# A change to a kernel

A Trainium2 kernel in raw Bass. Each change is traced through the code before it is run; then its result is given, and at the end why.

## The inputs

From the reference program:

~~~python
D_MODEL = 1024
BATCH = 1
SEQ = 512
DEPTH = 1
CHUNK = 64
BAND_CHUNKS = 9
ATTN_HEADS = 8
HEAD_DIM = 64
ATTN_WIDTH = ATTN_HEADS * HEAD_DIM
POOL_WINDOWS = (2, 4, 8, 16)
POOL_GROUPS = len(POOL_WINDOWS)
POOL_WIDTH = D_MODEL // 2
POOL_GROUP_DIM = POOL_WIDTH // POOL_GROUPS
MAX_REL_DIST = 256
N_REL = 2 * MAX_REL_DIST + 1
D_FF = 2816
CONV_WIDTH = 3
N_BRANCH = 2
IN_WIDTH = 3 * ATTN_WIDTH + POOL_WIDTH + N_BRANCH * D_MODEL
EPS = 1e-6
D_MIX = D_MODEL
GDN_HEADS = 4
GDN_DK = 128
GDN_DV = 128
GDN_CHUNK = 64
CONV_K = 4
A_LOG_MIN = 1.0
A_LOG_MAX = 8.0
DIFF_HEADS = 4
DIFF_D = 64
ROPE_THETA = 10000.0
Q_BLOCK = 128
LAMBDA_STD = 0.1
SUBLN_EPS = 1e-5
GDN_QK = GDN_HEADS * GDN_DK
GDN_V = GDN_HEADS * GDN_DV
DIFF_QK = DIFF_HEADS * 2 * DIFF_D
DIFF_V = DIFF_HEADS * 2 * DIFF_D
SPLIT_SIZES = (GDN_QK, GDN_QK, GDN_V, GDN_V, GDN_HEADS, GDN_HEADS,
               DIFF_QK, DIFF_QK, DIFF_V, DIFF_V)
D_IN_PROJ = sum(SPLIT_SIZES)
CONV_CH = 2 * GDN_QK + GDN_V
def setup_inputs(seed=0):
    out = dict(first_inputs(seed))
    for name, value in second_inputs(seed + 1).items():
        if name != "x":
            out[name + "_2"] = value
    return out
def setup_inputs(seed=0):
    import zlib
    import numpy as np
    out = dict(_drawn_inputs(seed))
    spreads = {}
    factors = {'b_gate': 8.0,
     'rel_bias': 4.597,
     'conv_b': 5.731,
     'w_norm_2': 5.555,
     'dt_bias_2': 8.0,
     'gdn_norm_w_2': 8.0,
     'q_norm_w_2': 8.0,
     'k_norm_w_2': 8.0,
     'lambda_q1_2': 6.196,
     'lambda_k1_2': 8.0,
     'subln_w_2': 8.0}
    for name, (base, spread) in spreads.items():
        noise = np.random.default_rng([zlib.crc32(name.encode()), seed]).standard_normal(out[name].shape)
        drawn = base * np.exp(spread * noise) if base else spread * noise
        out[name] = __import__('jax').numpy.asarray(drawn.astype(out[name].dtype))
    for name, factor in factors.items():
        out[name] = (out[name] * factor).astype(out[name].dtype)
    return out
~~~

## The kernel

This version passes the check below. Parts that the changes do not touch are left out, as marked.

~~~python
from contextlib import ExitStack
import concourse.bass as bass
from concourse import mybir
F32 = mybir.dt.float32
F32R = mybir.dt.float32r
ACT = mybir.ActivationFunctionType
ALU = mybir.AluOpType
AXX = mybir.AxisListType.X
P = 128
S = 512
D = 1024
KT = D // P
# ... lines 13 to 61 left out
    def at(self, turn, step):
        return self.sem, turn * self.per + self.place[step]
# ... lines 64 to 67 left out
class Rounds:
# ... lines 69 to 73 left out
    def fill(self, steps):
        while steps > 0 and self.dense:
            if next(self.dense[0], self) is self:
# ... lines 77 to 79 left out
    def __call__(self, steps):
        self.n += 1
        for chains in (self.taps, self.chains):
            for chain in list(chains):
                if next(chain, self) is self:
# ... lines 85 to 88 left out
    def convs_done(self):
        return self.conv_round is not None and self.n >= self.conv_round + 3
# ... lines 91 to 101 left out
def program(nc, ctx, x_in, w_units, w_ba, cols_in, mats_in, rope_in, rows_in, relb_in, window_in,
            wgrp_in, out):
    pe, dv, ac, gp, sp = nc.tensor, nc.vector, nc.scalar, nc.gpsimd, nc.sync
# ... lines 105 to 177 left out
    QG, UU, Wt, Kd, AT, VN, Oa = (
        sb("head_" + n, [P, S]) for n in ("QG", "U", "Wt", "Kd", "AT", "VN", "Oa"))
# ... lines 180 to 190 left out
    St = sb("St", [P, P])
# ... lines 192 to 200 left out
    PS = ctx.enter_context(nc.psum_tensor("PS", [P, 8, S], F32))
# ... lines 202 to 246 left out
    lam_dv = steps("lam_vector", ["prod", "sum", "diff", "lam", "subln", "ba_lo"])
# ... lines 248 to 272 left out
    scan_pe = steps("scan_tensor", [x for c in range(NT) for x in (("w", c), ("kv", c), ("o", c))])
    scan_dv = steps("scan_vector", ["start", *(
# ... lines 275 to 328 left out
    def second_block(rounds_of, first, chains_of, unit_of):
        for a, b in STAGES:
            st = rounds_of(a, b)
            st.scanning = b is not None
            st.dense = [unit_of(st, a, n) for n in ("c0", "c1", "c2", "z0")]
            if b is None:
# ... lines 335 to 340 left out
            while b is not None and not st.scores_done:
                st(PACE_SCORES)
            st.dense += [unit_of(st, a, n) for n in ("Kr", "Qb", "v")]
            while st.dense:
                st(PACE_PREP if b is not None else PACE_FIRST)
            while st.chains:
                st(0)
    def tensor_program():
        parts = (lambda r: Hh[:, r, :], lambda r: Hl[:, r, :])
        def products(n, bank, rhs, ks, first=True, last=True, ready=None, done=True):
# ... lines 351 to 592 left out
            pe.wait_ge(*prep_dv.at(i, "lt"))
            turn_tiles(b6, LT).then_inc(*prep_pe.tick(i, "turned"))
            yield
            yield
            yield
            yield
            for lv in levels:
                size = 1 << lv
                pe.wait_ge(*prep_gp.at(i, ("lm", lv)))
                pe.wait_ge(*prep_dv.at(i, ("t", lv - 1) if lv > 1 else "ti"))
                per_tile(b6, LmT, Ti).then_inc(*prep_pe.tick(i, ("y", lv)))
                yield
                yield
                pe.wait_ge(*prep_ac.at(i, ("y", lv)))
                H = P // 2
                if lv + 1 < N_LEVELS:
                    for t in range(NT):
                        pe.matmul(b7[:, t * H:(t + 1) * H], TiT[:, tok(t)],
                                  blocks(Y[:, tok(t)], size, 0), start=True, stop=True)
                for t in range(NT):
                    ins = pe.matmul(b7[:, 2 * P + t * H:2 * P + (t + 1) * H], Y[:, tok(t)],
                                    blocks(TiT[:, tok(t)], size, 1), start=True, stop=True)
                ins.then_inc(*prep_pe.tick(i, ("t", lv)))
                yield
                yield
            while st.scanning:
                yield
            turn_tiles(b6, CK).then_inc(*prep_pe.tick(i, "kt"))
            pe.wait_ge(*prep_dv.at(i, ("t", N_LEVELS - 1)))
            per_tile(b7, CK, CQ).then_inc(*prep_pe.tick(i, "qk"))
            yield
            yield
            pe.wait_ge(*prep_dv.at(i, "kd"))
            per_tile(b6, TiT, Vb).then_inc(*prep_pe.tick(i, "u"))
            pe.wait_ge(*prep_dv.at(i, "at"))
            per_tile(b7, Kb, TiT).then_inc(*prep_pe.tick(i, "w"))
            yield
        def pair_norms(st, i):
            while st.qk_round is None:
                yield
            bank = PS[:, B_S[0], :]
            pe.wait_ge(*qk_ac.at(i, "Qb"))
            if i:
                pe.wait_ge(*diff_ac.at(i - 1, ("p", NT - 1, 1)))
            for j in range(2):
                for t in range(NT):
                    ins = pe.matmul(bank[:, 8 * j + 2 * t:8 * j + 2 * t + 2], sq[:, j, tok(t)],
                                    mat(K_HALVES)[:, 0:P:HD], start=True, stop=True)
            ins.then_inc(*pair_pe.tick(i, "sums"))
            yield
            yield
            yield
        def scan(st, i):
            bank = PS[:, B_SCAN, :]
            pe.wait_ge(*prep_ac.at(i, "u"))
            pe.wait_ge(*prep_dv.at(i, "wt"))
            pe.wait_ge(*prep_gp.at(i, "qg"))
            for c in range(NT):
                own = tok(c)
                pe.wait_ge(*(scan_dv.at(i, ("o", c - 1)) if c else scan_dv.at(i, "start")))
                pe.matmul(bank[:, 0:P], Wt[:, own], St[:], start=True,
                          stop=True).then_inc(*scan_pe.tick(i, ("w", c)))
                yield
                yield
                pe.wait_ge(*scan_dv.at(i, ("v", c)))
                pe.matmul(bank[:, P:2 * P], Kd[:, own], VN[:, own], start=True,
                          stop=True).then_inc(*scan_pe.tick(i, ("kv", c)))
                pe.matmul(bank[:, 2 * P:3 * P], QG[:, own], St[:], start=True, stop=False)
                pe.matmul(bank[:, 2 * P:3 * P], AT[:, own], VN[:, own], start=False,
                          stop=True).then_inc(*scan_pe.tick(i, ("o", c)))
                yield
                yield
            st.scanning = False
            yield from out_norm(i, Oa, 0, B_SCAN)
        def out_norm(i, o, branch, bank):
            yield from idle(4)
            pe.wait_ge(*onorm_dv[branch].at(i, "scaled"))
            turn_tiles(PS[:, bank, :], o).then_inc(*onorm_pe[branch].tick(i, "turned"))
            yield
        def diff(st, i):
            s0, s1 = PS[:, B_S[0], :], PS[:, B_S[1], :]
            pe.wait_ge(*pair_dv.at(i, "q"))
            for t in range(NT):
                for c in range(2):
                    ins = pe.matmul(s0[c * HD:(c + 1) * HD, tok(t)],
                                    rqk_b[:, 1, t, c:c + 1].to_broadcast([P, HD]), ident[:],
                                    start=True, stop=True)
            ins.then_inc(*diff_pe.tick(i, "k"))
            if i:
                pe.wait_ge(*diff_ac.at(i - 1, ("p", NT - 1, 1)))
            pe.matmul(s1, mat(K_SWAP), Qb[:], start=True, stop=True).then_inc(*diff_pe.tick(i, "qs"))
            pe.wait_ge(*sum_read(G_P2 + 8 * i + UNIT_PLACE["v"]))
            if i:
                pe.wait_ge(*onorm_dv[1].at(i - 1, "out"))
            turn_tiles(PS[:, B_PT, :], Vd).then_inc(*diff_pe.tick(i, "vt"))
            yield
            yield
            pe.wait_ge(*diff_dv.at(i, "k"))
            pe.matmul(s0, mat(K_SWAP), Kr[:], start=True, stop=True).then_inc(*diff_pe.tick(i, "ks"))
            yield from idle(4)
            for n in range(NT + 1):
                qt, q_ = NT - 1 - n, NT - n
                nk = (qt + 1) * P
                if n < NT:
                    for a in range(2):
                        r = slice(HD * a, HD * a + HD)
                        if n:
                            pe.wait_ge(*diff_ac.at(i, ("p", n - 1, a)))
                        elif a == 0:
                            pe.wait_ge(*diff_gp.at(i, ("Kr", "sum")))
                            pe.wait_ge(*diff_dv.at(i, "kr"))
                        pe.matmul(PS[:, B_S[a], 0:nk], Qb[r, tok(qt)], Kr[r, 0:nk], start=True,
                                  stop=True).then_inc(*diff_pe.tick(i, ("s", n, a)))
                if n:
                    pe.wait_ge(*diff_dv.at(i, ("w", n - 1)))
                    pe.wait_ge(*diff_ac.at(i, ("out", n - 2) if n > 1 else "vt"))
                    for kt in range(q_ + 1):
                        ins = pe.transpose(PS[:, B_PT, tok(kt)], Wd[:, tok(kt)], ident[:])
                    ins.then_inc(*diff_pe.tick(i, ("turned", n - 1)))
                yield
                yield
                if n:
                    pe.wait_ge(*diff_ac.at(i, ("turned", n - 1)))
                    for kt in range(q_ + 1):
                        ins = pe.matmul(PS[:, B_PT, 0:P], tmp[:, 0, tok(kt)], Vdt[:, tok(kt)],
                                        start=kt == 0, stop=kt == q_)
                    ins.then_inc(*diff_pe.tick(i, ("out", n - 1)))
                yield
                yield
            st.scores_done = True
            yield from out_norm(i, Od, 1, B_PT)
        def chains_of(st, a, b):
            own = [pair_norms(st, a), prep(st, a)]
            return own + ([scan(st, b), diff(st, b)] if b is not None else [])
        def unit_of(st, a, name):
            j = UNIT_PLACE[name]
            n, g = U_P2 + 8 * a + j, G_P2 + 8 * a + j
            if n == U_P2:
                yield from first_unit(n, g, 2)
            elif n == U_P2 + 1:
                yield from second_unit(n, g, 2)
            else:
                yield from unit_steps(st, name, unit(n, g))
        second_block(lambda a, b: Rounds(), gate_chain, chains_of, unit_of)
        def split_outputs(st):
            for r in OUT_ORDER[:6]:
                st.out_ready.add(r)
                yield
        def projected(st, blocks_, n0, g0):
            for m, (k, r) in enumerate(blocks_):
                n, g, c = n0 + m // KT, g0 + k, m % KT
                begin = m == 0 or blocks_[m - 1][0] != k
                end = m + 1 == len(blocks_) or blocks_[m + 1][0] != k
                bank = group_begins(g) if begin else PS[:, g % 2, :]
                while r not in st.out_ready:
                    yield
                if c == 0:
                    pe.wait_ge(unit_split, n + 1)
                pe.wait_ge(out_lo, OUT_ORDER.index(r) + 1)
                s, w = n % RING, slice(c * P, (c + 1) * P)
                pe.matmul(bank, Wh[:, s, w], Hh[:, r, :], start=begin, stop=False)
                pe.matmul(bank, Wh[:, s, w], Hl[:, r, :], start=False, stop=False)
                ins = pe.matmul(bank, Wl[:, s, w], Hh[:, r, :], start=False, stop=end)
                if c == KT - 1:
                    ins.then_inc(unit_used, 1)
                elif end:
                    ins.then_inc(out_done, 1)
                yield
        st = Rounds()
        st.chains = [scan(st, GH - 1), diff(st, GH - 1), split_outputs(st)]
        st.dense = [projected(st, OUT_EARLY, U_OUT, G_OUT)]
        while st.chains:
            st(PACE_END)
        st.fill(1000)
        st.out_ready |= {GH - 1, 2 * GH - 1}
        drain(projected(st, OUT_LATE, U_OUT + 6, G_OUT + KT))
    def vector_program():
        mult, add, sub = ALU.mult, ALU.add, ALU.subtract
        def split(n):
            if n >= N_UNITS:
                return
            s = n % RING
            dv.wait_ge(unit_rounded, n + 1)
            dv.tensor_tensor(Wl[:, s, :], raw[:, s, :], Wh[:, s, :].bitcast(F32),
                             sub).then_inc(unit_split, 1)
        def unit(n, read):
            split(n + AHEAD)
            yield from idle(KT)
            dv.wait_ge(unit_used, n + 1)
            read()
            yield
        def norm_tile(turn, k, c):
            g = cols[:, c + k:c + k + 1]
# ... lines 786 to 902 left out
        def lambdas():
# ... lines 904 to 910 left out
            dv.tensor_tensor(neg_lam[:], lam[:, 3:4], lam[:, 2:3],
                             sub).then_inc(*lam_dv.tick(0, "diff"))
            dv.wait_ge(*lam_dv.at(0, "diff"))
# ... lines 914 to 970 left out
        def raised(j, n):
            def read():
# ... lines 973 to 976 left out
                if n is not None:
# ... lines 978 to 1034 left out
        def prep(st, i):
# ... lines 1036 to 1079 left out
            yield
            dv.wait_ge(*prep_gp.at(i, "l0"))
            dv.tensor_tensor(tiles(Ti[:]), over_tiles(ident[:]), tiles(Lm[:]),
                             sub).then_inc(*prep_dv.tick(i, "ti"))
            yield
            for lv in levels:
                size = 1 << lv
                yield
                yield
                yield
                dv.wait_ge(*prep_pe.at(i, ("t", lv)))
                if lv + 1 < N_LEVELS:
                    v = blocks(Ti[:], size, 0)
                    dv.tensor_tensor(v, v, b7[:, 0:2 * P].rearrange("p (g b) -> p g b", b=size), sub)
                v = blocks(TiT[:], size, 1)
                dv.tensor_tensor(v, v, b7[:, 2 * P:].rearrange("p (g b) -> p g b", b=size),
                                 sub).then_inc(*prep_dv.tick(i, ("t", lv)))
                yield
            while st.scanning:
                yield
            yield
            if i:
                dv.wait_ge(*scan_pe.at(i - 1, ("o", NT - 1)))
            dv.wait_ge(*prep_pe.at(i, "kt"))
            dv.tensor_tensor(tiles(Kb[:]), tiles(b6), over_cols(beta_eg[:, i, :]), mult)
            dv.tensor_tensor(tiles(Kd[:]), tiles(b6), over_cols(to_end[:, i, :]),
                             mult).then_inc(*prep_dv.tick(i, "kd"))
            dv.wait_ge(*prep_pe.at(i, "qk"))
            dv.tensor_tensor(AT[:], b7, DT[:], mult).then_inc(*prep_dv.tick(i, "at"))
            dv.wait_ge(*prep_gp.at(i, "rq"))
            dv.tensor_scalar(rq_scan[:], rqk[:, NT:], P ** -0.5, None,
                             mult).then_inc(*prep_dv.tick(i, "rq"))
            yield
            yield
            dv.wait_ge(*prep_pe.at(i, "w"))
            dv.tensor_copy(Wt[:], b7).then_inc(*prep_dv.tick(i, "wt"))
        def pair_norms(st, i):
            while st.qk_round is None:
                yield
            yield
            dv.wait_ge(*pair_pe.at(i, "sums"))
            dv.tensor_scalar(rqk_b[:].rearrange("p a t c -> p (a t c)"), PS[:, B_S[0], 0:16],
                             1.0 / HD, EPS, mult, add).then_inc(*pair_dv.tick(i, "ms"))
            yield
            yield
            dv.wait_ge(*pair_gp.at(i, "r"))
            dv.tensor_scalar(rqk_b[:, 0, :, :], rqk_b[:, 0, :, :], HD ** -0.5, None,
                             mult).then_inc(*pair_dv.tick(i, "q"))
        def scan(st, i):
            bank = PS[:, B_SCAN, :]
            dv.memset(St[:], 0.0).then_inc(*scan_dv.tick(i, "start"))
            for c in range(NT):
                own = tok(c)
                yield
                dv.wait_ge(*scan_pe.at(i, ("w", c)))
                dv.tensor_tensor(VN[:, own], UU[:, own], bank[:, 0:P],
                                 sub).then_inc(*scan_dv.tick(i, ("v", c)))
                yield
                yield
                dv.wait_ge(*scan_pe.at(i, ("o", c)))
                if not c:
                    dv.wait_ge(*scan_dv.at(i, "start"))
                dv.scalar_tensor_tensor(
                    out=St[:], in0=St[:], scalar=chunk_decay[:, i, c:c + 1], in1=bank[:, P:2 * P],
                    op0=mult, op1=add).then_inc(*scan_dv.tick(i, ("s", c)))
                dv.tensor_scalar(Oa[:, own], bank[:, 2 * P:3 * P], rq_scan[:, c:c + 1], None,
                                 mult).then_inc(*scan_dv.tick(i, ("o", c)))
                yield
            st.scanning = False
            yield from out_norm(i, Oa, 0, B_SCAN, EPS, col(C_GNORM))
        def out_norm(i, o, branch, bank, eps, weight):
            r, own = r_o[:, branch, :], onorm_dv[branch]
            yield
            dv.wait_ge(*onorm_ac[branch].at(i, "sq"))
            dv.tensor_scalar(r, r, 1.0 / P, eps, mult, add).then_inc(*own.tick(i, "ms"))
            yield
            yield
            dv.wait_ge(*onorm_gp[branch].at(i, "r"))
            dv.tensor_tensor(tiles(o[:]), tiles(o[:]), over_cols(r),
                             mult).then_inc(*own.tick(i, "scaled"))
            yield
            yield
            dv.wait_ge(*onorm_pe[branch].at(i, "turned"))
            dv.wait_ge(z_silu, i + 1)
            dv.scalar_tensor_tensor(out=O[:, i + GH * branch, :], in0=PS[:, bank, :], scalar=weight,
                                    in1=Zs[:, branch, :], op0=mult,
                                    op1=mult).then_inc(*own.tick(i, "out"))
        def diff(st, i):
            s0, s1 = PS[:, B_S[0], :], PS[:, B_S[1], :]
            yield
            dv.wait_ge(*diff_pe.at(i, "k"))
            dv.wait_ge(*qk_ac.at(i, "Kr"))
            dv.tensor_tensor(Kr[:], Kr[:], s0, mult).then_inc(*diff_dv.tick(i, "k"))
            yield
            dv.wait_ge(*diff_pe.at(i, "qs"))
            dv.tensor_tensor(tmp[:, 0, :], s1, rope[:, 1, :], mult).then_inc(*diff_dv.tick(i, "qr"))
            yield
            yield
            dv.wait_ge(*diff_pe.at(i, "ks"))
            dv.tensor_tensor(tmp[:, 1, :], s0, rope[:, 1, :], mult).then_inc(*diff_dv.tick(i, "kr"))
            yield
            yield
            for n in range(NT + 1):
                qt = NT - 1 - n
                nk, b = (qt + 1) * P, 2 * n
                yield
                if n < NT:
                    for a in range(2):
                        diag = PS[:, B_S[a], nk - P:nk]
                        dv.wait_ge(*diff_pe.at(i, ("s", n, a)))
                        dv.tensor_tensor(diag, diag, causal[:],
                                         add).then_inc(*diff_dv.tick(i, ("c", n, a)))
                        dv.wait_ge(*diff_dv.at(i, ("c", n, a)))
                        dv.tensor_reduce(nmax2[:, b + a:b + a + 1], PS[:, B_S[a], 0:nk], AXX, ALU.max,
                                         negate=True).then_inc(*diff_dv.tick(i, ("x", n, a)))
                    dv.wait_ge(*diff_dv.at(i, ("x", n, 1)))
                    dv.tensor_tensor(nmax2[:, b:b + 2], nmax2[:, b:b + 2], rqk_b[:, 0, qt, :],
                                     mult).then_inc(*diff_dv.tick(i, ("x", n)))
                yield
                yield
                if n < NT:
                    dv.wait_ge(*diff_ac.at(i, ("p", n, 1)))
                    dv.reciprocal(rinv2[:, b:b + 2],
                                  rsum2[:, b:b + 2]).then_inc(*diff_dv.tick(i, ("r", n)))
# ... lines 1204 to 1206 left out
                        in1=rsum2[:, b:b + 1], op0=mult,
                        op1=mult).then_inc(*diff_dv.tick(i, ("l", n)))
                    dv.wait_ge(*diff_dv.at(i, ("l", n)))
                    if n:
                        dv.wait_ge(*diff_pe.at(i, ("turned", n - 1)))
                    dv.scalar_tensor_tensor(
                        out=Wd[:, 0:nk], in0=P2[:, 1, 0:nk], scalar=neg_r[:, b:b + 1],
                        in1=P2[:, 0, 0:nk], op0=mult,
                        op1=add).then_inc(*diff_dv.tick(i, ("w", n)))
                yield
            st.scores_done = True
            yield from out_norm(i, Od, 1, B_PT, SUB_EPS, subln[:, 0:1])
        def conv_taps_of(a, j):
            c, y = C3[:, j, :], Yc[:, j % 2, :]
            for m, n in enumerate((2, 1, 0)):
                if m:
                    dv.wait_ge(conv_taps[j], 3 * a + m)
                else:
                    dv.wait_ge(conv_ac, 3 * a + j + 1)
                dv.scalar_tensor_tensor(
                    out=c[:, 3 - n:], in0=y[:, 0:S - 3 + n],
                    scalar=col(C_CONV2 + a * 12 + 4 * j + n), in1=c[:, 3 - n:], op0=mult,
                    op1=add).then_inc(conv_taps[j], 1)
                yield
        def read_of(st, a, name):
            g = G_P2 + 8 * a + UNIT_PLACE[name]
            def conv_read():
                j = int(name[1])
                if j == 2:
                    for chain in st.taps[:1]:
                        drain(chain)
                    dv.wait_ge(conv_taps[0], 3 * (a + 1))
                elif a:
                    dv.wait_ge(*qk_ac.at(a - 1, ("Qb", "Kr")[j]))
                dv.tensor_tensor(Yc[:, j % 2, :], PS[:, g % 2, :], RB[:],
                                 mult).then_inc(bank_read[g % 2], 1)
                st.taps.append(conv_taps_of(a, j))
            def z_read():
                if a:
                    dv.wait_ge(z_silu, a)
                read_scaled(Zr[:, int(name[1]), :], g)
            def qk_read():
                dv.wait_ge(conv_taps[2 if name == "Qb" else 1], 3 * (a + 1))
                read_scaled(Yc[:, 0 if name == "Qb" else 1, :], g)
            def v_read():
                if a:
                    dv.wait_ge(*diff_pe.at(a - 1, "vt"))
                read_scaled(Vd[:], g)
            return {"c": conv_read, "z": z_read, "K": qk_read, "Q": qk_read, "v": v_read}[name[0]]
        def unit_of(st, a, name):
            n = U_P2 + 8 * a + UNIT_PLACE[name]
            if n == U_P2:
                yield from first_unit(n, 2, post_tile(M2, 1, C_NORM2))
            elif n == U_P2 + 1:
                yield from second_unit(n, 2, read_of(st, a, "c0"), read_of(st, a, "c1"))
            else:
                yield from unit_steps(st, name, unit(n, read_of(st, a, name)))
        def chains_of(st, a, b):
            own = [pair_norms(st, a), prep(st, a)]
            return own + ([scan(st, b), diff(st, b)] if b is not None else [])
        second_block(lambda a, b: Rounds(), gate_chain, chains_of, unit_of)
        def split_output(m):
            r = OUT_ORDER[m]
            dv.wait_ge(out_hi, m + 1)
            dv.tensor_tensor(Hl[:, r, :], O[:, r, :], Hh[:, r, :].bitcast(F32),
                             sub).then_inc(out_lo, 1)
        def split_outputs(st):
            for m in range(6):
                split_output(m)
                st.out_ready.add(OUT_ORDER[m])
                yield
        def projected(st, blocks_, n0, g0):
            done = len([m for m in range(len(OUT_EARLY)) if last_ends(OUT_EARLY, m)[0]
                        and not last_ends(OUT_EARLY, m)[1]]) if n0 > U_OUT else 0
            for m, (k, r) in enumerate(blocks_):
                n, g = n0 + m // KT, g0 + k
                if m % KT == 0:
                    split(n + AHEAD)
                while r not in st.out_ready:
                    yield
                end, whole = last_ends(blocks_, m)
                if end:
                    done += not whole
                    if whole:
                        dv.wait_ge(unit_used, n + 1)
                    else:
                        dv.wait_ge(out_done, done)
                    dv.tensor_tensor(X[:, k, :], X[:, k, :], PS[:, g % 2, :],
                                     add).then_inc(bank_read[g % 2], 1)
                yield
        st = Rounds()
        st.chains = [scan(st, GH - 1), diff(st, GH - 1), split_outputs(st)]
        st.dense = [projected(st, OUT_EARLY, U_OUT, G_OUT)]
        while st.chains:
            st(PACE_END)
        st.fill(1000)
        st.out_ready |= {GH - 1, 2 * GH - 1}
        split_output(6)
        split_output(7)
        drain(projected(st, OUT_LATE, U_OUT + 6, G_OUT + KT))
    def scalar_program():
        def round_unit(n):
            if n >= N_UNITS:
                return
            s = n % RING
            ac.wait_ge(landed[s], 16 * (n // RING + 1))
            if n >= RING:
                ac.wait_ge(unit_used, n - RING + 1)
            ac.activation(Wh[:, s, :], raw[:, s, :], ACT.Copy).then_inc(unit_rounded, 1)
        def unit(n, behind=None):
            round_unit(n + AHEAD)
            yield from idle(KT)
            if behind:
                behind()
            yield
        def norm_tile(turn, k, c):
            ac.activation(Hh[:, k, :], X[:, k, :], ACT.Copy,
                          scale=col(c + k)).then_inc(*norm_ac.tick(turn, ("hh", k)))
            if k >= 2:
# ... lines 1326 to 1481 left out
        def prep(st, i):
# ... lines 1483 to 1524 left out
            if i:
                ac.wait_ge(*scan_dv.at(i - 1, ("o", NT - 1)))
            ac.activation(UU[:], b6, ACT.Copy).then_inc(*prep_ac.tick(i, "u"))
        def pair_norms(st, i):
            while st.qk_round is None:
                yield
            yield from idle(3)
        def scan(st, i):
            yield from idle(4 * NT)
            st.scanning = False
            yield from out_norm(i, Oa, VN, 0, scan_dv.at(i, ("o", NT - 1)))
# ... lines 1536 to 1542 left out
        def diff(st, i):
            yield
            ac.wait_ge(*diff_pe.at(i, "vt"))
            ac.activation(Vdt[:], PS[:, B_PT, :], ACT.Copy).then_inc(*diff_ac.tick(i, "vt"))
            yield
            yield from idle(4)
            for n in range(NT + 1):
                qt, q_ = NT - 1 - n, NT - n
                nk, b = (qt + 1) * P, 2 * n
                yield
                if n:
                    ac.wait_ge(*diff_pe.at(i, ("turned", n - 1)))
                    if n > 1:
                        ac.wait_ge(*diff_pe.at(i, ("out", n - 2)))
                    else:
                        ac.wait_ge(*diff_gp.at(i, ("Kr", "sum")))
                    ac.activation(tmp[:, 0, 0:(q_ + 1) * P], PS[:, B_PT, 0:(q_ + 1) * P],
                                  ACT.Copy).then_inc(*diff_ac.tick(i, ("turned", n - 1)))
                yield
                if n < NT:
                    ac.wait_ge(*diff_dv.at(i, ("x", n)))
                    if n:
                        ac.wait_ge(*diff_dv.at(i, ("w", n - 1)))
                    for a in range(2):
                        ac.activation(
                            P2[:, a, 0:nk], PS[:, B_S[a], 0:nk], ACT.Exp, bias=nmax2[:, b + a:b + a + 1],
                            scale=rqk_b[:, 0, qt, a:a + 1],
                            accum_out=rsum2[:, b + a:b + a + 1]).then_inc(*diff_ac.tick(i, ("p", n, a)))
                yield
                if n:
                    m = 2 * (n - 1)
                    ac.wait_ge(*diff_pe.at(i, ("out", n - 1)))
                    ac.activation(Od[:, tok(q_)], PS[:, B_PT, 0:P], ACT.Copy,
                                  scale=rinv2[:, m:m + 1]).then_inc(*diff_ac.tick(i, ("out", n - 1)))
                yield
            st.scores_done = True
            yield from out_norm(i, Od, Wd, 1, diff_ac.at(i, ("out", NT - 1)))
        def read_of(st, a, name):
            g = G_P2 + 8 * a + UNIT_PLACE[name]
            def first_tap_of():
                j = int(name[1])
                ac.wait_ge(*sum_read(g))
                if a:
                    ac.wait_ge(*prep_pe.at(a - 1, "w"))
                    ac.wait_ge(*prep_gp.at(a - 1, "qg"))
                ac.activation(C3[:, j, :], Yc[:, j % 2, :], ACT.Identity, bias=0.0,
                              scale=col(C_CONV2 + a * 12 + 4 * j + 3)).then_inc(conv_ac, 1)
            def weighted():
                dst, j, c = (Qb, 0, C_QNORM) if name == "Qb" else (Kr, 1, C_KNORM)
                ac.wait_ge(*sum_read(g))
                if a:
                    ac.wait_ge(*diff_pe.at(a - 1, ("s", NT - 1, 1)))
                ac.wait_ge(*prep_pe.at(a, "sums"))
                ac.activation(dst[:], Yc[:, j, :], ACT.Copy, scale=col(c))
                ac.activation(sq[:, j, :], Yc[:, j, :], ACT.Square).then_inc(*qk_ac.tick(a, name))
            return {"c": first_tap_of, "K": weighted, "Q": weighted}.get(name[0])
        def unit_of(st, a, name):
            n = U_P2 + 8 * a + UNIT_PLACE[name]
            if n == U_P2:
                yield from first_unit(n, post_tile(1, C_NORM2))
            elif n == U_P2 + 1:
                round_unit(n + AHEAD)
                yield from idle(KT)
                read_of(st, a, "c0")()
                read_of(st, a, "c1")()
                yield
            else:
                yield from unit_steps(st, name, unit(n, read_of(st, a, name)))
        def chains_of(st, a, b):
            own = [pair_norms(st, a), prep(st, a)]
            return own + ([scan(st, b), diff(st, b)] if b is not None else [])
        second_block(lambda a, b: Rounds(), gate_chain, chains_of, unit_of)
        def split_output(m):
            r = OUT_ORDER[m]
            ac.wait_ge(*onorm_dv[r // GH].at(r % GH, "out"))
            ac.activation(Hh[:, r, :], O[:, r, :], ACT.Copy).then_inc(out_hi, 1)
        def split_outputs(st):
            for m in range(6):
                if m == 0:
                    ac.wait_ge(unit_used, U_OUT)
                split_output(m)
                st.out_ready.add(OUT_ORDER[m])
                yield
        def projected(st, blocks_, n0, g0, final=False):
            for m, (k, r) in enumerate(blocks_):
                n, g = n0 + m // KT, g0 + k
                if m % KT == 0:
                    round_unit(n + AHEAD)
                while r not in st.out_ready:
                    yield
                if final and last_ends(blocks_, m)[0]:
                    ac.wait_ge(*sum_read(g))
                    ac.dma_start(out[:, k, :], X[:, k, :]).then_inc(stored, 16)
                yield
        st = Rounds()
        silu_gates(GH - 1)
        st.chains = [scan(st, GH - 1), diff(st, GH - 1), split_outputs(st)]
        st.dense = [projected(st, OUT_EARLY, U_OUT, G_OUT)]
        while st.chains:
            st(PACE_END)
        st.fill(1000)
        st.out_ready |= {GH - 1, 2 * GH - 1}
        split_output(6)
        split_output(7)
        drain(projected(st, OUT_LATE, U_OUT + 6, G_OUT + KT, final=True))
        ac.wait_ge(stored, 16 * KT)
    def gpsimd_program():
        mult, add, power = ALU.mult, ALU.add, ALU.pow
        def norm_factors(turn):
            gp.wait_ge(*norm_dv.at(turn, "ms"))
            gp.tensor_tensor(rstd[:], rstd[:], half[:, 0:NT],
                             power).then_inc(*norm_gp.tick(turn, "rstd"))
        def squares_added(turn):
            base = turn * (KT + 1)
            if turn == 0:
                gp.wait_ge(*mix_dv.at(N_MIX - 1, "lo"))
            else:
                gp.wait_ge(up_lo, FT)
            gp.memset(ssum[:], 0.0).then_inc(square_added, 1)
            for k in range(KT):
                gp.wait_ge(square_done, turn * KT + k + 1)
                gp.wait_ge(square_added, base + k + 1)
                gp.tensor_tensor(ssum[:], ssum[:], sq[:, k % 2, :], add).then_inc(square_added, 1)
        def post_norm(turn, M):
            gp.wait_ge(*post_dv.at(turn, "ms"))
            gp.tensor_tensor(rstd[:], rstd[:], half[:, 0:NT],
                             power).then_inc(*post_gp.tick(turn, "rstd"))
            gp.wait_ge(*post_ac.at(turn, "rb"))
            for k in range(KT):
                if SHARE[k]:
# ... lines 1673 to 1701 left out
        def prep(st, i):
# ... lines 1703 to 1730 left out
                if lv + 1 < N_LEVELS:
                    gp.wait_ge(*prep_pe.at(i, ("y", lv)))
                    level_mask(lv + 1)
                yield
                yield
                yield
            while st.scanning:
                yield
            yield
            gp.wait_ge(*prep_pe.at(i, "qk"))
            if i:
                gp.wait_ge(*scan_pe.at(i - 1, ("o", NT - 1)))
            gp.tensor_tensor(QG[:], CQ, EG[:], mult).then_inc(*prep_gp.tick(i, "qg"))
            yield
            yield
        def pair_norms(st, i):
            while st.qk_round is None:
                yield
            yield from idle(2)
            gp.wait_ge(*pair_dv.at(i, "ms"))
            r2 = rqk_b[:].rearrange("p a t c -> p (a t c)")
            gp.tensor_tensor(r2, r2, half[:, 0:16], power).then_inc(*pair_gp.tick(i, "r"))
            yield
        def scan(st, i):
            yield from idle(4 * NT)
            st.scanning = False
            yield from out_norm(i, 0)
        def out_norm(i, branch):
            r = r_o[:, branch, :]
            yield
            yield
            gp.wait_ge(*onorm_dv[branch].at(i, "ms"))
            gp.tensor_tensor(r, r, half[:, 0:NT], power).then_inc(*onorm_gp[branch].tick(i, "r"))
            yield from idle(3)
        def diff(st, i):
            yield from idle(2)
            for name, x, t, turned, scaled in (("Qb", Qb, 0, "qs", "qr"), ("Kr", Kr, 1, "ks", "kr")):
                gp.wait_ge(*diff_pe.at(i, turned))
                gp.tensor_tensor(x[:], x[:], rope[:, 0, :],
                                 mult).then_inc(*diff_gp.tick(i, (name, "cos")))
                yield
                gp.wait_ge(*diff_gp.at(i, (name, "cos")))
                gp.wait_ge(*diff_dv.at(i, scaled))
                gp.tensor_tensor(x[:], x[:], tmp[:, t, :],
                                 add).then_inc(*diff_gp.tick(i, (name, "sum")))
                yield
            yield from idle(4 * (NT + 1))
            st.scores_done = True
            yield from out_norm(i, 1)
        def unit_of(st, a, name):
            steps_ = idle(KT + 1)
            if U_P2 + 8 * a + UNIT_PLACE[name] == U_P2 + 1:
                yield from idle(3)
                norm_factors(2)
                yield from idle(KT - 2)
            else:
                yield from unit_steps(st, name, steps_)
        def chains_of(st, a, b):
            own = [pair_norms(st, a), prep(st, a)]
            return own + ([scan(st, b), diff(st, b)] if b is not None else [])
        second_block(lambda a, b: Rounds(), gate_chain, chains_of, unit_of)
        st = Rounds()
        st.chains = [scan(st, GH - 1), diff(st, GH - 1), idle(6)]
        while st.chains:
            st(0)
    def sync_program():
        sp.dma_start(X[:, 0:2, :], x_in[:, 0:2, :]).then_inc(x_loaded[0], 16)
        for n in range(N_UNITS):
            s = n % RING
            if n >= RING:
                sp.wait_ge(unit_split, n - RING + 1)
            sp.dma_start(raw[:, s, :], w_units[n]).then_inc(landed[s], 16)
    sync_program()
    scalar_program()
    gpsimd_program()
    vector_program()
    tensor_program()
def _units(np, w):
    k, n = w.shape
    return w.reshape(k // P, P, n // P, P).transpose(2, 1, 0, 3)
def _layout(np, inp):
    w1 = _units(np, inp["w_in"][0])
    order = []
    for h in range(PAIRS):
        order += [h, 4 + h, 8 + h, 12 + h, *range(16 + 4 * h, 20 + 4 * h)]
    p1 = w1[order]
    mix = np.concatenate([_units(np, inp["w_attn_out"][0]), _units(np, inp["w_pool_out"][0])], axis=2)
    wo = _units(np, inp["w_o"][0])
    up = _units(np, inp["w_up"][0])
    up = up.reshape(2, FT, P, KT, P).transpose(1, 0, 2, 3, 4).reshape(2 * FT, P, KT, P)
    down = _units(np, inp["w_down"][0])
    down = np.concatenate([down, np.zeros((KT, P, 24 - FT, P), np.float32)], axis=2)
    down = down.reshape(KT, P, 3, KT, P).transpose(0, 2, 1, 3, 4).reshape(24, P, KT, P)
    w2 = inp["w_in_2"][0]
    n = 4 * GH * P
    big = np.concatenate([w2[:, :n], w2[:, n + 2 * GH:]], axis=1)
    p2 = _units(np, big).reshape(8, GH, P, KT, P)[[0, 1, 2, 3, 7, 5, 4, 6]]
    p2 = p2.transpose(1, 0, 2, 3, 4).reshape(32, P, KT, P)
    wout = _units(np, inp["w_out_2"][0])
    wout = np.stack([wout[k, :, r] for k, r in OUT_EARLY + OUT_LATE]).reshape(KT, KT, P, P)
    wout = wout.transpose(0, 2, 1, 3)
    units = np.concatenate([p1, mix, wo, up, down, p2, wout], axis=0)
    units = np.ascontiguousarray(units).reshape(N_UNITS, P, D)
    w_ba = np.ascontiguousarray(w2[:, n:n + 2 * GH].reshape(KT, P, 2 * GH).transpose(1, 0, 2))
    def by_part(v):
        return v.reshape(-1, P).T
    conv = np.concatenate([inp["conv_w"][0], inp["conv_b"]], axis=0)
    conv = conv.reshape(4, 2, FT, P).transpose(3, 2, 1, 0).reshape(P, 4 * 2 * FT)
    conv2 = inp["conv_w_2"][0].reshape(4, 3, GH, P).transpose(3, 2, 1, 0).reshape(P, 48)
    cols = np.concatenate(
        [by_part(inp[k][0]) for k in ("norm_mix_pre", "norm_mix_post", "norm_ffn_pre",
                                      "norm_ffn_post", "w_norm_2", "b_gate", "pool_scale")]
        + [conv, conv2, by_part(inp["gdn_norm_w_2"][0])]
        + [np.concatenate([inp[k][0], inp[k][0]])[:, None] for k in ("q_norm_w_2", "k_norm_w_2")]
        + [by_part(inp["subln_w_2"][0])], axis=1)
    rows = np.concatenate([inp["a_log_2"][0], inp["dt_bias_2"][0], inp["lambda_q1_2"][0],
                           inp["lambda_k1_2"][0], inp["lambda_q2_2"][0], inp["lambda_k2_2"][0]])
    rows = np.broadcast_to(rows[None, :], (P, N_ROWS))
    rb = inp["rel_bias"][0]
    mid = (rb.shape[1] - 1) // 2
# ... lines 1851 to 1893 left out
~~~

## The check

Each version is built for the chip and then run in the instruction-level simulator with its race detector on. The run must end, and the outputs must be finite and agree with the reference within bounds. A version can fail by a data race, a semaphore race, a deadlock, NaN or inf, wrong values, a read of memory that it has not written, or a refusal by the build. The simulator fills memory that was never written with NaN and refuses most reads of bytes that still belong to an earlier tile.

## Change 1, to the kernel above

~~~diff
--- before.py
+++ after.py
@@ -649,15 +649,17 @@
             pe.wait_ge(*prep_gp.at(i, "qg"))
             for c in range(NT):
                 own = tok(c)
-                pe.wait_ge(*(scan_dv.at(i, ("o", c - 1)) if c else scan_dv.at(i, "start")))
+                pe.wait_ge(*(scan_dv.at(i, ("s", c - 1)) if c else scan_dv.at(i, "start")))
                 pe.matmul(bank[:, 0:P], Wt[:, own], St[:], start=True,
                           stop=True).then_inc(*scan_pe.tick(i, ("w", c)))
+                if c:
+                    pe.wait_ge(*scan_dv.at(i, ("o", c - 1)))
+                pe.matmul(bank[:, 2 * P:3 * P], QG[:, own], St[:], start=True, stop=False)
                 yield
                 yield
                 pe.wait_ge(*scan_dv.at(i, ("v", c)))
                 pe.matmul(bank[:, P:2 * P], Kd[:, own], VN[:, own], start=True,
                           stop=True).then_inc(*scan_pe.tick(i, ("kv", c)))
-                pe.matmul(bank[:, 2 * P:3 * P], QG[:, own], St[:], start=True, stop=False)
                 pe.matmul(bank[:, 2 * P:3 * P], AT[:, own], VN[:, own], start=False,
                           stop=True).then_inc(*scan_pe.tick(i, ("o", c)))
                 yield
@@ -1136,12 +1138,13 @@
                                  sub).then_inc(*scan_dv.tick(i, ("v", c)))
                 yield
                 yield
-                dv.wait_ge(*scan_pe.at(i, ("o", c)))
+                dv.wait_ge(*scan_pe.at(i, ("kv", c)))
                 if not c:
                     dv.wait_ge(*scan_dv.at(i, "start"))
                 dv.scalar_tensor_tensor(
                     out=St[:], in0=St[:], scalar=chunk_decay[:, i, c:c + 1], in1=bank[:, P:2 * P],
                     op0=mult, op1=add).then_inc(*scan_dv.tick(i, ("s", c)))
+                dv.wait_ge(*scan_pe.at(i, ("o", c)))
                 dv.tensor_scalar(Oa[:, own], bank[:, 2 * P:3 * P], rq_scan[:, c:c + 1], None,
                                  mult).then_inc(*scan_dv.tick(i, ("o", c)))
                 yield
~~~

### Trace

1. The diff, in order.
   - Tensor `scan`: the wait before the `w` product goes from `("o", c - 1)` to `("s", c - 1)`. It touches `scan_dv`, `Wt`, `St`, `bank[:, 0:P]`.
   - Tensor: a wait on `("o", c - 1)` for c > 0 and the `QG`·`St` matmul into `bank[:, 2 * P:3 * P]` move up, before the `v` wait and `kv`. The old `QG` line goes.
   - Vector `scan`: the wait before the `St` update goes from `("o", c)` to `("kv", c)`.
   - Vector: a wait on `("o", c)` is added before the `Oa` read.
   - Bank, shapes and semaphore names stay the same.

2. Geometry. `PS` is `[P, 8, S]` in F32, and S = 512 floats is 2 KiB. So `bank = PS[:, B_SCAN, :]` is one PSUM bank. Columns 0:128 hold w, 128:256 hold kv and 256:384 hold o. Every access covers all 128 partitions, hence the same four quadrants.

3. Semaphores and liveness. The vector queue still ticks `start`, then v, s, o for each chunk, and the tensor queue still ticks w, kv, o. No increment moves out of that order.
   - c=0: PE waits `start`, issues w and QG, then waits v(0). DVE waits w(0) and ticks v(0). PE ticks kv(0) and o(0). DVE ticks s(0), then o(0).
   - c=1: s(0) releases w and o(0) releases QG.
   - c=3, the last since S/P = 4, runs the same way and `out_norm` follows.
   
   There is no cycle, and each semaphore has one producing queue, so C and D find nothing here.

4. `St` hazard: can DVE overwrite `St` while QG still reads it? DVE now waits `kv(c)`, and QG(c) precedes kv(c) on PE. The Trainium skill's tensor-engine page says matmuls start and end in program order, so kv(c) complete means QG(c) complete. w(c) is earlier still. For the next trip, w(1) waits s(0), and QG(1) comes after that wait. This one is ordered.

5. `VN` and `Oa`. VN(c) is written into its own columns `tok(c)` before v(c), and PE waits v(c) before kv and AT. `Oa[:, own]` is read from bank columns 2P:3P after the added `("o", c)` wait, and QG(c+1) waits DVE's o(c). By byte range, each region has its producer and consumer ordered. The remaining question is the bank as a whole.

6. c=0: what runs beside DVE's v read? PE: w(0) with `.then_inc(("w", 0))`, then QG(0) with no wait, since `if c:` is false. DVE: `wait_ge(("w", 0))`, then `tensor_tensor(VN..., bank[:, 0:P])`. Nothing orders QG(0)'s write to columns 256:384 against that read of columns 0:128. The Trainium skill's PSUM page counts a TensorE write and a VectorE read of one bank and quadrant as a collision, disjoint columns included. Before the change PE stood at `wait_ge(("v", c))` at this point, so the pair was separated.

7. Two more pairs of the same kind.
   - After kv(0), PE goes straight to AT(0), writing 256:384, while DVE, released by `("kv", 0)`, reads 128:256 for `St`.
   - At c=1, w(1) is released by s(0) and writes 0:128 while DVE, once o(0) has arrived, reads 256:384 into `Oa`. The wait on DVE's o(0) comes only after w(1).
   
   A middle trip c=2 repeats all three patterns. At c=3 there is no later w, but the first two patterns remain.

8. Accumulation: does AT still add onto QG? The new order on PE is QG `start=True, stop=False` in 256:384, then kv `start=True` in 128:256, then AT `start=False` in 256:384. By the PSUM page, a first matmul clears the written bits of the whole 2 KiB bank across the quadrants it writes. kv(c) therefore clears the bits QG(c) set, and AT(c) overwrites instead of adding. The `QG`·`St` term is lost.

9. Effect on the numbers. At c=0 `St` is zero from `memset`, so the lost term is zero. From c=1 to c=3 the inter-chunk part of `Oa` is missing, finite but wrong. In the old order kv came before QG, so the open group was not disturbed. This fault is certain on every schedule.

10. Operand rules. The moved matmul keeps its operands, shape and engine, and QG is ready by `wait_ge(*prep_gp.at(i, "qg"))` ahead of the loop. `Wt` and `UU` waits are unchanged. Nothing new arises for the build or for unwritten reads.

11. Weighing. Two faults stand: unordered same-bank accesses from chunk 0 of the first scan, and the destroyed accumulation from chunk 1. The overlaps follow directly from their releasing semaphores, with PE having no wait at all in between, so they are expected on practically any schedule, and they occur while the kernel runs. The forecast is a PSUM bank conflict reported as a race first, with wrong values as the alternative if the detector judges by bytes only.

Verdict before the run: it fails with a data race (chance of passing: 3 in 100).

### Result

The version failed with a data race.

~~~text
PsumBankConflict: PSUM bank conflict (core 0): DVE READ(PS) and the earlier PE WRITE(PS) both use PSUM bank 2, partitions 0-31, and nothing orders them: the earlier instruction is PE instruction #3416 and engine DVE is only synchronized with PE instructions through #3415.
Prior Instruction I-8386 :  PE Matmult out=[dt.float32@PS_set+1280:[[4096, 128], [1, 128]]] in=[dt.float32@St_130_set:[[128, 128], [1, 128]], dt.float32@head_QG_112_set:[[512, 128], [1, 128]]] start_tensor_calc=True stop_tensor_calc=False tile_size=(128, 128) tile_position=(0, 0) 
Current Instruction I-3585 : DVE TensorTensor wait:S[scan_tensor]>=1 out=[dt.float32@head_VN_117_set:[[512, 128], [1, 128]]] in=[dt.float32@head_U_113_set:[[512, 128], [1, 128]], dt.float32@PS_set+1024:[[4096, 128], [1, 128]]] op=AluOpType.subtract  update:S[scan_vector]++1
~~~

## Trying a fix

Step 6 found this: I-8386 is `QG`·`St` (PE #3416, PS+1280), unordered with I-3585's PS+1024 read in bank 2; count 1 covers only #3415. Steps 7 and 8 need curing too. One bank requires alternating engine phases; here `AT` goes before `kv`.

~~~diff
--- before.py
+++ after.py
@@ -271,5 +271,5 @@
     pair_pe, pair_dv = steps("pair_norm_tensor", ["sums"]), steps("pair_norm_vector", ["ms", "q"])
     pair_gp = steps("pair_norm_gpsimd", ["r"])
-    scan_pe = steps("scan_tensor", [x for c in range(NT) for x in (("w", c), ("kv", c), ("o", c))])
+    scan_pe = steps("scan_tensor", [x for c in range(NT) for x in (("w", c), ("o", c), ("kv", c))])
     scan_dv = steps("scan_vector", ["start", *(
         x for c in range(NT) for x in (("v", c), ("s", c), ("o", c)))])
@@ -650,17 +650,15 @@
             for c in range(NT):
                 own = tok(c)
-                pe.wait_ge(*(scan_dv.at(i, ("s", c - 1)) if c else scan_dv.at(i, "start")))
-                pe.matmul(bank[:, 0:P], Wt[:, own], St[:], start=True,
-                          stop=True).then_inc(*scan_pe.tick(i, ("w", c)))
-                if c:
-                    pe.wait_ge(*scan_dv.at(i, ("o", c - 1)))
-                pe.matmul(bank[:, 2 * P:3 * P], QG[:, own], St[:], start=True, stop=False)
+                pe.wait_ge(*(scan_dv.at(i, ("o", c - 1)) if c else scan_dv.at(i, "start")))
+                pe.matmul(bank[:, 0:P], Wt[:, own], St[:], start=True, stop=True)
+                pe.matmul(bank[:, 2 * P:3 * P], QG[:, own], St[:], start=True,
+                          stop=False).then_inc(*scan_pe.tick(i, ("w", c)))
                 yield
                 yield
                 pe.wait_ge(*scan_dv.at(i, ("v", c)))
+                pe.matmul(bank[:, 2 * P:3 * P], AT[:, own], VN[:, own], start=False,
+                          stop=True).then_inc(*scan_pe.tick(i, ("o", c)))
                 pe.matmul(bank[:, P:2 * P], Kd[:, own], VN[:, own], start=True,
                           stop=True).then_inc(*scan_pe.tick(i, ("kv", c)))
-                pe.matmul(bank[:, 2 * P:3 * P], AT[:, own], VN[:, own], start=False,
-                          stop=True).then_inc(*scan_pe.tick(i, ("o", c)))
                 yield
                 yield
@@ -1102,5 +1100,5 @@
             yield
             if i:
-                dv.wait_ge(*scan_pe.at(i - 1, ("o", NT - 1)))
+                dv.wait_ge(*scan_pe.at(i - 1, ("kv", NT - 1)))
             dv.wait_ge(*prep_pe.at(i, "kt"))
             dv.tensor_tensor(tiles(Kb[:]), tiles(b6), over_cols(beta_eg[:, i, :]), mult)
~~~

`w` is now signalled by QG, so the `VN` read follows both writes. `AT` adds onto QG before kv clears the bank's bits, and DVE's `kv` wait covers both results. The next w waits for `o` on the vector queue. The swapped step list keeps three counts per chunk; `Kd` is now guarded by `kv`. The remaining risk is a left-out wait on `o` that also meant kv, or a left-out rule on step order. Chance of passing: 91 in 100.

The patched version passed the check.

The run confirms that the patched version passes; it was not run on a chip. The patch cures both faults: engine phases alternate on the bank, and `AT` adds before kv clears bits. It keeps `QG`·`St` ahead of the `v` wait, but gives up w's release by `s` and the `St` update overlapping `AT`. The `Kd` hunk is not proven alone: the vector queue already waits on kv in `scan`.

## Why change 1 failed

The deciding rule, from the message and the PSUM skill page, is that order is owed per bank and quadrant, not per byte. Before the change, PE stood at the `v` wait until the read into `VN` was done, the vector wait on `("o", c)` put both of its other reads after `AT`, and the tensor wait on `("o", c - 1)` kept the next w product behind them.

The accumulation needs its own rule: no other `start=True` matmul may fall between `QG` and `AT` in that bank and those quadrants. Before the change `kv` came ahead of `QG`.

A chip is harmed too where the accesses overlap: the page reports `PSUM_COLLISION`, status 1004 and mostly wrong data for colliding readers, even at disjoint columns (not run).

The trace in hindsight. Step 6 decided it, naming the exact pair the message prints. Two phrases of the trace are inexact. In step 1 the wait on `("o", c - 1)` does not move up: it stood before the `w` product and now stands after it. In step 11 "no wait at all in between" holds for `QG` at c=0; from c=1 PE waits on `("o", c - 1)` there, which the vector queue ticks before its read into `VN`, so that wait does not order the pair.

Recounted: 512 floats of 4 bytes make 2 KiB; four chunks; the overlap of step 6 can occur at c=0 to 3, and the `w(c+1)` overlap at c=0 to 2, as step 7 says. Step 7's further pairs follow from the printed waits, but no message showed them.

Steps 8 and 9 hold for a chip by the PSUM page, though the run stopped before any values were compared.

Step 3 rests partly on the left-out `steps` helper for single-queue ticking; the message's semaphore names agree with it. The result settles step 11's doubt: the detector judges by bank.

To carry over. When a matmul or a PSUM read moves ahead of a wait, or its wait names an earlier step, check every other engine that may then be accessing its PSUM bank and quadrants, even at other columns. Check also whether another `start=True` matmul in the same bank and quadrants now falls inside an open accumulation group.
